# A change to a kernel

A Trainium2 kernel in Tile for eight cores. Each change is traced through the code before it is run; then its result is given, and at the end why.

## The inputs

From the reference program:

~~~python
D_MODEL = 1024
BATCH = 1
SEQ = 512
DEPTH = 1
N_META = 16
D_CONV_GRP = D_MODEL
CONV_WIDTH = 3
CONV_HEADS = 8
SSD_HEADS = 16
SSD_HEAD_DIM = 64
D_SSD = SSD_HEADS * SSD_HEAD_DIM
SSD_GROUPS = 4
D_STATE = 128
SSD_CONV = 4
CHUNK = 128
D_MIX = D_CONV_GRP + D_SSD
SSD_XBC = D_SSD + 2 * SSD_GROUPS * D_STATE
D_IN_PROJ = 3 * D_CONV_GRP + D_SSD + SSD_XBC + SSD_HEADS
N_EXPERTS = 32
TOP_K = 4
D_FF = D_MODEL
SWIGLU_ALPHA = 1.702
SWIGLU_LIMIT = 7.0
MOE_BLOCK = 128
EPS = 1e-5
kernel_name = "hymba_conv_ssd_moe_layer"
_drawn_inputs = setup_float32
def setup_float32(seed: int = 0) -> dict:
    key = jax.random.key(0)
    ks = jax.random.split(key, 24)
    f32 = jnp.float32
    nrm = lambda k, shp, s: jax.random.normal(k, shp, f32) * s
    dt = jnp.exp(jax.random.uniform(ks[9], (DEPTH, SSD_HEADS), f32)
                 * (jnp.log(0.1) - jnp.log(0.001)) + jnp.log(0.001))
    return {
        "x": nrm(ks[0], (BATCH, SEQ, D_MODEL), 1.0),
        "meta_tokens": nrm(ks[1], (N_META, D_MODEL), 1.0),
        "norm_mix_w": 1.0 + nrm(ks[2], (DEPTH, D_MODEL), 0.02),
        "w_in": nrm(ks[3], (DEPTH, D_MODEL, D_IN_PROJ), D_MODEL ** -0.5),
        "conv_short_w": nrm(ks[4], (DEPTH, CONV_WIDTH, D_CONV_GRP), CONV_WIDTH ** -0.5),
        "conv_norm_w": 1.0 + nrm(ks[5], (DEPTH, D_CONV_GRP), 0.02),
        "ssd_conv_w": nrm(ks[6], (DEPTH, SSD_CONV, SSD_XBC), SSD_CONV ** -0.5),
        "ssd_conv_b": nrm(ks[7], (DEPTH, SSD_XBC), 0.01),
        "ssd_dt_bias": dt + jnp.log(-jnp.expm1(-dt)),
        "ssd_a_log": jnp.log(jax.random.uniform(ks[8], (DEPTH, SSD_HEADS), f32, 1.0, 16.0)),
        "ssd_d": 1.0 + nrm(ks[10], (DEPTH, SSD_HEADS), 0.1),
        "ssd_norm_w": 1.0 + nrm(ks[11], (DEPTH, D_SSD), 0.02),
        "w_out": nrm(ks[12], (DEPTH, D_MIX, D_MODEL), D_MIX ** -0.5),
        "norm_ffn_w": 1.0 + nrm(ks[13], (DEPTH, D_MODEL), 0.02),
        "router_w": nrm(ks[14], (DEPTH, D_MODEL, N_EXPERTS), D_MODEL ** -0.5),
        "router_b": nrm(ks[15], (DEPTH, N_EXPERTS), 0.01),
        "w_gate_up": nrm(ks[16], (DEPTH, N_EXPERTS, D_MODEL, 2 * D_FF), D_MODEL ** -0.5),
        "b_gate_up": nrm(ks[17], (DEPTH, N_EXPERTS, 2 * D_FF), 0.01),
        "w_down": nrm(ks[18], (DEPTH, N_EXPERTS, D_FF, D_MODEL), D_FF ** -0.5),
        "b_down": nrm(ks[19], (DEPTH, N_EXPERTS, D_MODEL), 0.01),
        "norm_final_w": 1.0 + nrm(ks[20], (D_MODEL,), 0.02),
    }
def setup_float32(seed=0):
    import zlib
    import numpy as np
    out = dict(_drawn_inputs(seed))
    spreads = {}
    factors = {'b_gate_up': 8.0, 'b_down': 8.0, 'norm_final_w': 2.946}
    for name, (base, spread) in spreads.items():
        noise = np.random.default_rng([zlib.crc32(name.encode()), seed]).standard_normal(out[name].shape)
        drawn = base * np.exp(spread * noise) if base else spread * noise
        out[name] = __import__('jax').numpy.asarray(drawn.astype(out[name].dtype))
    for name, factor in factors.items():
        out[name] = (out[name] * factor).astype(out[name].dtype)
    return out
def setup_inputs():
    return {k: jnp.asarray(v).astype(jnp.bfloat16) for k, v in setup_float32(0).items()}
~~~

## The kernel

This version passes the check below. Parts that the changes do not touch are left out, as marked.

~~~python
from concourse import mybir
import concourse.bass as bass
ALL = ("core_a", "core_b", "hbm")
AF = mybir.ActivationFunctionType
OP = mybir.AluOpType
BF = mybir.dt.bfloat16
F32 = mybir.dt.float32
AX = mybir.AxisListType
ET = mybir.EngineType
EPS = 1e-5
C = 96
NSLOT = 8
LNEXP = "natural_log_exp_and_others"
SILU = "silu_and_others"
DBG = {}
def input_shard_spec():
    return {
        "w_gate_up": (None, ALL, None, None),
        "w_down": (None, ALL, None, None),
        "b_gate_up": (None, ALL, None),
        "b_down": (None, ALL, None),
        "conv_short_w": (None, None, ALL),
        "conv_norm_w": (None, ALL),
        "ssd_norm_w": (None, ALL),
        "ssd_dt_bias": (None, ALL),
        "ssd_a_log": (None, ALL),
        "ssd_d": (None, ALL),
    }
def kernel(tc, ins, outs):
    nc = tc.nc
    out = outs[0]
    V, A, T, G, SP = nc.vector, nc.scalar, nc.tensor, nc.gpsimd, nc.sync
    GROUPS = [list(range(8))]
    pid = nc.partition_id()
    grp = pid // 2
    def dbg(name, ap):
        if name in DBG:
            d = nc.dram_tensor("dbg_" + name, list(ap.shape), ap.dtype)
            SP.dma_start(out=d[tuple(slice(None) for _ in ap.shape)], in_=ap)
    def dep(a, b, why):
        tc.add_manual_dep(a.ins, b.ins.name,
                          mybir.DependencyInfo(mybir.DependencyClass.Sync, mybir.DependencyReason.DATA), reason=why)
    def gather_all(dst, src, stream):
        with tc.collective(replica_groups=GROUPS, shared_outs=[dst], sems=1, stream=stream) as cc:
            inc = cc.remote_dma_broadcast_einops(dst, src, remote_sem=cc.sems[0], repeat="R p f -> S p R f")
            cc.wait_inc(cc.sems[0], inc, acquire=[dst])
    with (
        tc.sbuf_pool(name="keep", bufs=1) as kp,
        tc.sbuf_pool(name="wts", bufs=NSLOT) as wp,
    ):
        hpay = [kp.tile([128, 2, 194], BF, name=f"hpay{i}") for i in range(2)]
        hall = [kp.tile([128, 8, 388], BF, name=f"hall{i}") for i in range(2)]
        vb = kp.tile([128, 72], F32, name="vb")
        rbt = kp.tile([128, 32], BF, name="rbt")
        bdn = kp.tile([4, 1024], BF, name="bdn")
        epsc = kp.tile([128, 1], F32, name="epsc")
        onec = kp.tile([128, 1], F32, name="onec")
        ones = kp.tile([128, 128], BF, name="ones")
        ident = kp.tile([128, 128], BF, name="ident")
        Us = kp.tile([128, 128], BF, name="Us")
        iota1 = kp.tile([128, C], BF, name="iota1")
        esel = kp.tile([4, 4, C], BF, name="esel")
        with (
            tc.sbuf_pool(name="mx", bufs=1) as mp,
            tc.sbuf_pool(name="sp", bufs=2) as sp_,
            tc.psum_pool(name="pm", bufs=2) as pm,
            tc.manual_schedule(engines={ET.Activation}),
        ):
            A.preload_act_table_set(LNEXP)
            X = wp.tile([128, 8192], BF, name="xslot", tag="w")
            W = wp.tile([128, 8192], BF, name="winslot", tag="w")
            xt = X[:, 0:4096].rearrange("p (t d) -> p t d", t=4)
            xn = X[:, 4096:8192].rearrange("p (t d) -> p t d", t=4)
            xm = mp.tile([16, 2, 1024], BF, name="xm", tag="acc")
            rowsA = mp.tile([32, 128], BF, name="rowsA")
            rowsB = mp.tile([72, 128], BF, name="rowsB")
            x2 = ins["x"][0].rearrange("(t p) d -> t p d", p=128)
            for t in range(4):
                SP.dma_start(out=xt[:, t], in_=x2[t])
            SP.dma_start(out=xm[:, 0], in_=ins["meta_tokens"][:, :])
            V.memset(rowsA[:], 0.0)
            A.dma_start(out=rowsA[0:8, :], in_=ins["norm_mix_w"][0].rearrange("(k p) -> k p", p=128))
            w3 = ins["w_in"][0].rearrange("(k p) e -> p k e", p=128)
            offs = {"B": 5120 + grp * 128, "C": 5632 + grp * 128, "xs": 4096 + pid * 128, "z": 3072 + pid * 128,
                    "cx": 2048 + pid * 128, "cc": 1024 + pid * 128, "cb": pid * 128}
            win = {}
# ... lines 87 to 92 left out
            G.memset(ones[:], 1.0)
            G.affine_select(out=ident[:], in_=ones[:], compare_op=OP.is_equal, fill=0.0, base=0,
                            pattern=[[-1, 128]], channel_multiplier=1)
            V.memset(epsc[:], EPS)
            V.memset(onec[:], 1.0)
            for q, off in enumerate([pid * 128, 1024 + grp * 128, 1536 + grp * 128]):
                G.dma_start(out=rowsA[8 + 4 * q:12 + 4 * q, :], in_=ins["ssd_conv_w"][0, :, bass.ds(off, 128)])
                G.dma_start(out=rowsA[20 + q:21 + q, :], in_=ins["ssd_conv_b"][:, bass.ds(off, 128)])
            dtb = mp.tile([128, 2], BF, name="dtb")
            G.dma_start(out=dtb[:], in_=ins["ssd_dt_bias"][0].partition_broadcast(128))
            alog = mp.tile([128, 2], BF, name="alog")
            G.dma_start(out=alog[:], in_=ins["ssd_a_log"][0].partition_broadcast(128))
            U = mp.tile([128, 128], BF, name="U")
            G.affine_select(out=U[:], in_=ones[:], compare_op=OP.is_ge, fill=0.0, base=0,
                            pattern=[[1, 128]], channel_multiplier=-1)
            Ls = mp.tile([128, 128], BF, name="Ls")
            G.affine_select(out=Ls[:], in_=ones[:], compare_op=OP.is_gt, fill=0.0, base=0,
                            pattern=[[-1, 128]], channel_multiplier=1)
            zb = mp.tile([128, 256], BF, name="zb")
            G.memset(zb[:], 0.0)
            NEG = mp.tile([128, 2, 128], BF, name="NEG")
# ... lines 114 to 119 left out
            dcb = mp.tile([128, 1], BF, name="dcb")
            for h in range(2):
                G.dma_start(out=dcb[64 * h:64 * h + 64, :], in_=ins["ssd_d"][0, h:h + 1].partition_broadcast(64))
            wo = mp.tile([128, 16, 128], BF, name="wo")
            SP.dma_start(out=wo[:], in_=ins["w_out"][0].rearrange("(k p) e -> p k e", p=128)[:, :, bass.ds(pid * 128, 128)])
            xcol = mp.tile([128, 4, 128], BF, name="xcol")
            SP.dma_start(out=xcol[:], in_=ins["x"][0].rearrange("(t p) d -> p t d", p=128)[:, :, bass.ds(pid * 128, 128)])
            rwc = mp.tile([128, 32], BF, name="rwc")
# ... lines 128 to 140 left out
            def wload(e, part):
                w = wp.tile([128, 8192], BF, name=f"w{e}_{part}", tag="w")
                if part < 2:
                    w3_ = w[:].rearrange("p (k f) -> p k f", k=4)
                    src = ins["w_gate_up"][0, e].rearrange("(k p) f -> p k f", p=128)[:, 4 * part:4 * part + 4]
                else:
                    w3_ = w[:].rearrange("p (k f) -> p k f", k=8)
                    src = ins["w_down"][0, e].rearrange("(k p) f -> p k f", p=128)
                step = 1 if part < 2 else 2
                for k in range(4):
                    prev.append(SP.dma_start(out=w3_[:, step * k:step * k + step], in_=src[:, step * k:step * k + step]))
# ... lines 152 to 155 left out
            def wnext(n):
                for _ in range(n):
                    wload(*pieces.pop(0))
            wnext(NSLOT - 2)
            va = mp.tile([128, 32], F32, name="va")
            diag = mp.tile([128, 15, 128], BF, name="diag")
            nT = mp.tile([128, 8, 528], BF, name="nT", tag="nT")
            uT = {q: mp.tile([128, 531], BF, name="u_" + q) for q in ("B", "C", "xs")}
            sT = {q: mp.tile([128, 528], BF, name="s_" + q) for q in ("B", "C", "xs")}
            for q in uT:
                V.memset(uT[q][:, 0:3], 0.0)
            cxs = mp.tile([128, 528], BF, name="cxs", tag="cxs")
            uc = mp.tile([128, 530], BF, name="uc")
            V.memset(uc[:, 0:2], 0.0)
            cbs = mp.tile([128, 512], BF, name="cbs")
            zs = mp.tile([128, 512], BF, name="zs")
            pva = pm.tile([128, 32], BF, name="pva", tag="tr")
            T.transpose(pva[:, 0:8], rowsA[0:8, :], ident[0:8, 0:8])
            V.tensor_copy(va[:, 0:8], pva[:, 0:8])
            ss = mp.tile([128, 5], F32, name="ss")
            rs = mp.tile([128, 5], F32, name="rs")
            tiles = [(1, xt[:, 0], xn[:, 0], 128, 16), (0, xm[:, 0], xm[:, 1], 16, 0)] + \
                    [(t + 1, xt[:, t], xn[:, t], 128, 16 + 128 * t) for t in range(1, 4)]
            for i, x_, xn_, P, off in tiles:
                A.activation(out=xn_, in_=x_, func=AF.Square, accum_out=ss[:P, i:i + 1])
                A.activation(out=rs[:P, i:i + 1], in_=ss[:P, i:i + 1], func=AF.Ln, scale=1.0 / 1024, bias=epsc[:P])
                A.activation(out=rs[:P, i:i + 1], in_=rs[:P, i:i + 1], func=AF.Exp, scale=-0.5)
                V.tensor_scalar(out=xn_, in0=x_, scalar1=rs[:P, i:i + 1], scalar2=None, op0=OP.mult)
                pt = pm.tile([128, 8, 128], BF, name="pt", tag="tr")
                for k in range(8):
                    T.transpose(pt[:, k, 0:P], xn_[:, 128 * k:128 * k + 128], ident[:P, :P])
                V.tensor_tensor(out=nT[:, :, off:off + P], in0=pt[:, :, 0:P],
                                in1=va[:, 0:8].unsqueeze(2).to_broadcast([128, 8, P]), op=OP.mult)
            dbg("nT", nT[:])
            halves = [(0, 272), (272, 528)]
            def proj(nme, lo, hi):
                ps = pm.tile([128, 512], F32, name="ps_" + nme, tag="pj")
                for k in range(8):
                    T.matmul(ps[:, 0:hi - lo], win[nme][:, k], nT[:, k, lo:hi], start=(k == 0), stop=(k == 7))
                return ps
            def conv(nme, q, lo, hi):
                ps = pm.tile([128, 512], F32, name="pc_" + nme, tag="pj")
                for k in range(4):
                    T.matmul(ps[:, 0:hi - lo], diag[:, 4 * q + k], uT[nme][:, lo + k:hi + k], start=(k == 0), stop=(k == 3))
                A.activation(out=sT[nme][:, lo:hi], in_=ps[:, 0:hi - lo], func=AF.Silu, bias=va[:, 20 + q:21 + q])
            lo, hi = halves[0]
            for nme in ("B", "C", "xs"):
                ps = proj(nme, lo, hi)
                A.copy(uT[nme][:, 3 + lo:3 + hi], ps[:, 0:hi - lo])
            pdt = pm.tile([128, 5, 2], F32, name="pdt", tag="pd", bufs=1)
            for i, x_, xn_, P, off in tiles:
                for k in range(8):
                    T.matmul(pdt[:P, i, :], nT[:, k, off:off + P], wdt[:, k, :], start=(k == 0), stop=(k == 7))
            dtr = mp.tile([128, 5, 2], F32, name="dtr")
# ... lines 210 to 212 left out
            dta = mp.tile([128, 5, 2], F32, name="dta")
            V.scalar_tensor_tensor(out=dta[:], in0=dtr[:], scalar=-1.0, in1=dtr[:], op0=OP.mult, op1=OP.min)
            aexp = mp.tile([128, 2], F32, name="aexp")
# ... lines 216 to 218 left out
            dt1 = mp.tile([128, 5, 2], F32, name="dt1")
            V.scalar_tensor_tensor(out=dt1[:], in0=dtr[:], scalar=0.0, in1=dta[:], op0=OP.max, op1=OP.add)
            dt = mp.tile([128, 5, 2], F32, name="dt")
# ... lines 222 to 224 left out
            da = mp.tile([128, 5, 2], F32, name="da")
            V.scalar_tensor_tensor(out=da[:], in0=dt[:], scalar=-1.0, in1=aexp[:].unsqueeze(1).to_broadcast([128, 5, 2]),
                                   op0=OP.mult, op1=OP.mult)
            dah = mp.tile([128, 5, 2], BF, name="dah")
            V.tensor_copy(dah[:], da[:])
            dal = mp.tile([128, 5, 2], BF, name="dal")
            V.tensor_tensor(out=dal[:], in0=da[:], in1=dah[:], op=OP.subtract)
            dabh = mp.tile([128, 8, 128], BF, name="dabh", tag="d1")
            V.tensor_copy(dabh[:], dah[:, 1:5].rearrange("p c h -> p (c h)").unsqueeze(2).to_broadcast([128, 8, 128]))
            dabl = mp.tile([128, 8, 128], BF, name="dabl", tag="d2")
            V.tensor_copy(dabl[:], dal[:, 1:5].rearrange("p c h -> p (c h)").unsqueeze(2).to_broadcast([128, 8, 128]))
            pcol = pm.tile([128, 2, 10], F32, name="pcol", tag="pd", bufs=1)
            dhf, dlf = dah[:].rearrange("p c h -> p (c h)"), dal[:].rearrange("p c h -> p (c h)")
            T.matmul(pcol[:, 0], U[:], dhf, start=True, stop=False)
            T.matmul(pcol[:, 0], U[:], dlf, start=False, stop=True)
            T.matmul(pcol[:, 1], Ls[:], dhf, start=True, stop=False)
            T.matmul(pcol[:, 1], Ls[:], dlf, start=False, stop=True)
            nacs = mp.tile([128, 10], F32, name="nacs")
            V.tensor_scalar(out=nacs[:], in0=pcol[:, 0], scalar1=-1.0, scalar2=None, op0=OP.mult)
            dte = mp.tile([128, 5, 2], F32, name="dte")
            A.activation(out=dte[:].rearrange("p c h -> p (c h)"), in_=pcol[:, 1], func=AF.Exp)
            V.tensor_tensor(out=dte[:], in0=dte[:], in1=dt[:], op=OP.mult)
            eab = mp.tile([128, 4, 2, 2, 128], BF, name="eab")
            for c in range(1, 5):
                pab = pm.tile([128, 2, 2, 128], F32, name="pab", tag="sm")
                for h in range(2):
                    i = 2 * (c - 1) + h
                    T.matmul(pab[:, 0, h], dabh[:, i], U[:], start=True, stop=False)
                    T.matmul(pab[:, 0, h], dabl[:, i], U[:], start=False, stop=True)
                for h in range(2):
                    i = 2 * (c - 1) + h
                    T.matmul(pab[:, 1, h], dabh[:, i], U[:], start=True, stop=False)
                    T.matmul(pab[:, 1, h], dabl[:, i], U[:], start=False, stop=False)
                    T.matmul(pab[:, 1, h], ident[:], NEG[:, h], start=False, stop=True)
                A.activation(out=eab[:, c - 1, 0], in_=pab[:, 0], func=AF.Exp)
                for h in range(2):
                    A.activation(out=eab[:, c - 1, 1, h], in_=pab[:, 1, h], func=AF.Exp, bias=nacs[:, 2 * c + h:2 * c + h + 1])
            dbg("dt", dt[:])
            pva2 = pm.tile([128, 32], BF, name="pva2", tag="tr")
            T.transpose(pva2[:], rowsA[:], ident[0:32, 0:32])
            V.tensor_copy(va[:, 8:32], pva2[:, 8:32])
            for q in range(3):
                for k in range(4):
                    i = 4 * q + k
                    V.tensor_scalar(out=diag[:, i], in0=ident[:], scalar1=va[:, 8 + i:9 + i], scalar2=None, op0=OP.mult)
            A.preload_act_table_set(SILU)
            for q, nme in enumerate(("xs", "B", "C")):
                conv(nme, q, *halves[0])
            lo, hi = halves[1]
            for nme in ("B", "C", "xs"):
                ps = proj(nme, lo, hi)
                A.copy(uT[nme][:, 3 + lo:3 + hi], ps[:, 0:hi - lo])
            for q, nme in enumerate(("xs", "B", "C")):
                conv(nme, q, *halves[1])
            for lo, hi in halves:
                ps = proj("z", lo, hi)
                l2 = max(lo, 16)
                A.activation(out=zs[:, l2 - 16:hi - 16], in_=ps[:, l2 - lo:hi - lo], func=AF.Silu)
            A.preload_act_table_set(LNEXP)
            for i in range(12, 15):
                V.tensor_scalar(out=diag[:, i], in0=ident[:], scalar1=va[:, 11 + i:12 + i], scalar2=None, op0=OP.mult)
            dcf = mp.tile([128, 1], F32, name="dcf")
            V.tensor_copy(dcf[:], dcb[:])
            py = pm.tile([128, 512], F32, name="py", tag="py", bufs=1)
            st = mp.tile([128, 128], F32, name="st")
            ysp = [mp.tile([128, 260], BF, name=f"ysp{i}") for i in range(2)]
            ysall = mp.tile([128, 2, 8, 260], BF, name="ysall", tag="nT")
            ycp = mp.tile([128, 512], BF, name="ycp")
            ycall = mp.tile([128, 8, 512], BF, name="ycall")
            stb_box = [None]
            def chunk(c):
                lo, P = (0, 16) if c == 0 else (16 + 128 * (c - 1), 128)
                stb = stb_box[0]
                ptx = pm.tile([128, 2, 128], BF, name="ptx", tag="tr")
                T.transpose(ptx[:P, 0], sT["xs"][:, lo:lo + P], ident[:])
                px3 = ptx[:P, 0].rearrange("s (h p) -> s h p", h=2)
                if c < 4:
                    xdd = sp_.tile([128, 2, 64], BF, name="xdd")
                    bsb = sp_.tile([128, 128], BF, name="bsb")
                    T.transpose(ptx[:P, 1], sT["B"][:, lo:lo + P], ident[:])
                    A.copy(bsb[:P], ptx[:P, 1])
                    V.tensor_tensor(out=xdd[:P], in0=px3, in1=dte[:P, c].unsqueeze(2).to_broadcast([P, 2, 64]), op=OP.mult)
                    pst = pm.tile([128, 128], F32, name="pst", tag="sm")
                    T.matmul(pst[:], bsb[:P], xdd[:P].rearrange("s h p -> s (h p)"), start=True, stop=True)
                if c > 0:
                    xdt = sp_.tile([128, 2, 64], BF, name="xdt")
                    V.tensor_tensor(out=xdt[:P], in0=px3, in1=dt[:P, c].unsqueeze(2).to_broadcast([P, 2, 64]), op=OP.mult)
                    pcb = pm.tile([128, 128], F32, name="pcb", tag="sm")
                    T.matmul(pcb[:], sT["B"][:, lo:lo + 128], sT["C"][:, lo:lo + 128], start=True, stop=True)
                    M = sp_.tile([128, 2, 128], BF, name="M")
                    V.tensor_tensor(out=M[:], in0=eab[:, c - 1, 1], in1=pcb[:].unsqueeze(1).to_broadcast([128, 2, 128]), op=OP.mult)
                    Cs = sp_.tile([128, 2, 128], BF, name="Cs")
                    V.tensor_tensor(out=Cs[:], in0=eab[:, c - 1, 0], in1=sT["C"][:, lo:lo + 128].unsqueeze(1).to_broadcast([128, 2, 128]), op=OP.mult)
                    yo = 128 * (c - 1)
                    for h in range(2):
                        o = py[64 * h:64 * h + 64, yo:yo + 128]
                        T.matmul(o, xdt[:, h], M[:, h], start=True, stop=False)
                        T.matmul(o, stb[:, 64 * h:64 * h + 64], Cs[:, h], start=False, stop=True)
                if c < 4:
                    stb = sp_.tile([128, 128], BF, name="stb")
                    if c == 0:
                        V.tensor_copy(st[:], pst[:])
                    else:
                        for h in range(2):
                            s_ = slice(64 * h, 64 * h + 64)
                            V.scalar_tensor_tensor(out=st[:, s_], in0=st[:, s_], scalar=eab[:, c - 1, 0, h, 127:128], in1=pst[:, s_],
                                                   op0=OP.mult, op1=OP.add)
                    V.tensor_copy(stb[:], st[:])
                    stb_box[0] = stb
            def gated(i):
                lo = 256 * i
                y2 = mp.tile([128, 256], F32, name=f"y2_{i}", tag="d1")
                V.scalar_tensor_tensor(out=y2[:], in0=sT["xs"][:, 16 + lo:272 + lo], scalar=dcf[:], in1=py[:, lo:lo + 256], op0=OP.mult, op1=OP.add)
                yz = sp_.tile([128, 256], BF, name="yz")
                V.tensor_tensor(out=yz[:], in0=y2[:], in1=zs[:, lo:lo + 256], op=OP.mult)
                V.tensor_scalar(out=ysp[i][:, 0:256], in0=yz[:], scalar1=va[:, 27:28], scalar2=None, op0=OP.mult)
                sq = sp_.tile([128, 256], BF, name="sq")
                A.activation(out=sq[:], in_=yz[:], func=AF.Square)
                psq = pm.tile([128, 2], F32, name="psq", tag="sm")
                for t in range(2):
                    T.matmul(psq[:, t:t + 1], sq[:, 128 * t:128 * t + 128], ones[:, 0:1], start=True, stop=True)
                pay = ysp[i][:, 256:260].rearrange("p (t j) -> p t j", j=2)
                V.tensor_copy(pay[:, :, 0], psq[:])
                V.tensor_tensor(out=pay[:, :, 1], in0=psq[:], in1=pay[:, :, 0], op=OP.subtract)
                gather_all(ysall[:, i], ysp[i][:], f"ys{i}")
            for c in range(3):
                chunk(c)
            gated(0)
            for lo, hi in halves:
                ps = proj("cx", lo, hi)
                A.copy(cxs[:, lo:hi], ps[:, 0:hi - lo])
                ps = proj("cc", lo, hi)
                V.tensor_tensor(out=uc[:, 2 + lo:2 + hi], in0=ps[:, 0:hi - lo], in1=cxs[:, lo:hi], op=OP.mult)
                ps = proj("cb", lo, hi)
                l2 = max(lo, 16)
                A.copy(cbs[:, l2 - 16:hi - 16], ps[:, l2 - lo:hi - lo])
            for c in range(3, 5):
                chunk(c)
            pcv = pm.tile([128, 512], F32, name="pcv", tag="pj")
            for k in range(3):
                T.matmul(pcv[:], diag[:, 12 + k], uc[:, 16 + k:528 + k], start=(k == 0), stop=(k == 2))
            yc = mp.tile([128, 512], BF, name="yc")
            V.tensor_tensor(out=yc[:], in0=pcv[:], in1=cbs[:], op=OP.mult)
            sqc = mp.tile([128, 512], BF, name="sqc", tag="cxs")
            A.activation(out=sqc[:], in_=yc[:], func=AF.Square)
            psc = pm.tile([128, 512], F32, name="psc", tag="pj")
            T.matmul(psc[:], ones[:], sqc[:], start=True, stop=True)
            ln = mp.tile([128, 512], F32, name="ln", tag="d2")
            A.activation(out=ln[:], in_=psc[:], func=AF.Ln, scale=1.0 / 128, bias=epsc[:])
            A.activation(out=ln[:], in_=ln[:], func=AF.Exp, scale=-0.5)
            V.scalar_tensor_tensor(out=ycp[:], in0=yc[:], scalar=va[:, 26:27], in1=ln[:], op0=OP.mult, op1=OP.mult)
            gather_all(ycall[:], ycp[:], "yc")
            gated(1)
            dbg("ycp", ycp[:]); dbg("ysp0", ysp[0][:])
            pvb = pm.tile([128, 72], BF, name="pvb", tag="tr")
            T.transpose(pvb[:], rowsB[:], ident[0:72, 0:72])
            V.tensor_copy(vb[:], pvb[:])
            acc = mp.tile([128, 4, 128], F32, name="acc", tag="acc")
            for i in range(2):
                pcw = pm.tile([128, 2, 128], F32, name="pcw", tag="pd", bufs=1)
                for t2 in range(2):
                    t = 2 * i + t2
                    for k in range(8):
                        T.matmul(pcw[:, t2], ycall[:, k, 128 * t:128 * t + 128], wo[:, k], start=(k == 0), stop=(k == 7))
                V.tensor_tensor(out=acc[:, 2 * i:2 * i + 2], in0=pcw[:], in1=xcol[:, 2 * i:2 * i + 2], op=OP.add)
                sg = sp_.tile([128, 4, 2], F32, name="sg")
                V.tensor_reduce(out=sg[:], in_=ysall[:, i, :, 256:260].rearrange("p (g r) (t j) -> p g t r j", r=2, j=2),
                                axis=AX.XY, op=OP.add)
                rg = sp_.tile([128, 4, 2], F32, name="rg")
                A.activation(out=rg[:], in_=sg[:], func=AF.Ln, scale=1.0 / 256, bias=epsc[:])
                A.activation(out=rg[:], in_=rg[:], func=AF.Exp, scale=-0.5)
                hp = hpay[i]
                hsq = sp_.tile([128, 2], F32, name="hsq")
                sqj = sp_.tile([128, 128], BF, name="sqj")
                pht = pm.tile([128, 2, 128], BF, name="pht", tag="tr")
                hT = sp_.tile([128, 2, 128], BF, name="hT")
                plg = pm.tile([128, 2, 32], F32, name="plg", tag="sm")
                for t2 in range(2):
                    t = 2 * i + t2
                    pw = pm.tile([128, 4, 128], F32, name="pw", tag="pj")
                    for g in range(4):
                        for r in range(2):
                            k = 2 * g + r
                            T.matmul(pw[:, g], ysall[:, i, k, 128 * t2:128 * t2 + 128], wo[:, 8 + k], start=(r == 0), stop=(r == 1))
                    for g in range(4):
                        o = hp[:, t2, 0:128] if g == 3 else acc[:, t]
                        V.scalar_tensor_tensor(out=o, in0=pw[:, g], scalar=rg[:, g, t2:t2 + 1], in1=acc[:, t], op0=OP.mult, op1=OP.add)
                    T.transpose(pht[:, t2], hp[:, t2, 0:128], ident[:])
                    V.tensor_scalar(out=hT[:, t2], in0=pht[:, t2], scalar1=va[:, 28:29], scalar2=None, op0=OP.mult)
                    A.activation(out=sqj[:], in_=hp[:, t2, 0:128], func=AF.Square, accum_out=hsq[:, t2:t2 + 1])
                    T.matmul(plg[:, t2], hT[:, t2], rwc[:], start=True, stop=True)
                V.tensor_copy(hp[:, :, 160], hsq[:])
                V.tensor_tensor(out=hp[:, :, 193], in0=hsq[:], in1=hp[:, :, 160], op=OP.subtract)
                V.tensor_copy(hp[:, :, 128:160], plg[:])
                V.tensor_tensor(out=hp[:, :, 161:193], in0=plg[:], in1=hp[:, :, 128:160], op=OP.subtract)
                gather_all(hall[i][:], hp[:].rearrange("p t f -> p (t f)"), f"h{i}")
            dbg("hpay0", hpay[0][:])
        with tc.sbuf_pool(name="moe", bufs=1) as ep:
            wfin = ep.tile([32, 1024], BF, name="wfin")
            G.dma_start(out=wfin[:], in_=ins["norm_final_w"][:].partition_broadcast(32))
            hv = [hall[i][:].rearrange("p r (t f) -> p r t f", t=2) for i in range(2)]
            gl = ep.tile([128, 4, 4], F32, name="gl")
            mk = ep.tile([128, 4, 4], BF, name="mk")
            rsf = ep.tile([128, 4], F32, name="rsf")
            S = ep.tile([128, 4, 4, C], BF, name="S")
            gm = ep.tile([128, 4, 32], F32, name="gm")
            lg = ep.tile([128, 4, 32], F32, name="lg")
            m8 = ep.tile([128, 4, 8], F32, name="m8")
            nm = ep.tile([128, 4], F32, name="nm")
            gs = ep.tile([128, 4], F32, name="gs")
            with tc.psum_pool(name="pr", bufs=2) as pr:
                for i in range(2):
                    pl = pr.tile([128, 2, 33], F32, name="pl", tag="pl")
# ... lines 438 to 458 left out
                ppos = pr.tile([128, 4, 4], F32, name="ppos", tag="pos", bufs=1)
# ... lines 460 to 462 left out
                posm = ep.tile([128, 4, 4], F32, name="posm")
                V.scalar_tensor_tensor(out=posm[:], in0=ppos[:], scalar=1.0, in1=mk[:], op0=OP.add, op1=OP.mult)
            A.preload_act_table_set(SILU)
            g17 = ep.tile([128, 4, 4], F32, name="g17")
# ... lines 467 to 471 left out
            ST = ep.tile([C, 4, 4, 128], BF, name="ST")
            ysb = [ep.tile([C, 1024], BF, name=f"ysb{e}") for e in range(4)]
            part = [ep.tile([128, 2, 1024], BF, name=f"part{i}") for i in range(2)]
# ... lines 475 to 479 left out
            ):
                def combine(es, base):
                    n = 0
                    for t in range(4):
                        for hf in range(2):
                            o = part[t // 2][:, t % 2, 512 * hf:512 * hf + 512]
                            ps = pyy.tile([128, 512], F32, name="pcomb", tag="y")
# ... lines 487 to 499 left out
                for e in range(4):
                    xg = ew.tile([128, 8, C], BF, name="xg")
                    for dq in range(2):
                        px = pq.tile([128, 4, C], F32, name="px", tag="q")
# ... lines 504 to 508 left out
                    Ge = ew.tile([128, 4, C], BF, name="Ge")
# ... lines 510 to 512 left out
                    pst2 = pq.tile([C, 4, 128], BF, name="pst2", tag="q")
# ... lines 514 to 517 left out
                    gl_ = ew.tile([128, 8, C], BF, name="gl_")
                    ln_ = ew.tile([128, 8, C], BF, name="ln_")
                    for fq in range(2):
                        for which in range(2):
                            hps = ph.tile([128, 4, C], F32, name="hps", tag="h")
# ... lines 523 to 535 left out
                    sg_ = ew.tile([128, 8, C], BF, name="sg_")
                    A.activation(out=sg_[:], in_=gl_[:], func=AF.Silu, scale=1.702)
                    V.tensor_scalar(out=ln_[:], in0=ln_[:], scalar1=7.0, scalar2=-7.0, op0=OP.min, op1=OP.max)
                    act = ew.tile([128, 8, C], BF, name="act")
                    V.scalar_tensor_tensor(out=act[:].rearrange("p a c -> p (a c)"), in0=ln_[:].rearrange("p a c -> p (a c)"), scalar=1.0,
                                           in1=sg_[:].rearrange("p a c -> p (a c)"), op0=OP.add, op1=OP.mult)
                    for hf in range(2):
                        yps = pyy.tile([C, 512], F32, name="yps", tag="y")
# ... lines 544 to 559 left out
            moe = [ep.tile([32, 1024], BF, name=f"moe{i}") for i in range(2)]
            fo = [ep.tile([32, 1024], BF, name=f"fo{i}") for i in range(2)]
            s3 = [ep.tile([32, 1], F32, name=f"s3{i}") for i in range(2)]
            fall = [ep.tile([128, 2, 1024], BF, name=f"fall{i}") for i in range(2)]
# ... lines 564 to 579 left out
~~~

## The check

Each version is built for the chip and then run in the instruction-level simulator with its race detector on. The run must end, and the outputs must be finite and agree with the reference within bounds. A version can fail by a data race, a semaphore race, a deadlock, NaN or inf, wrong values, a read of memory that it has not written, or a refusal by the build. The simulator fills memory that was never written with NaN and refuses most reads of bytes that still belong to an earlier tile. Tile gives a tile its slot at its first write; tiles of one tag take their slots in the order in which the code first writes them, while other ready work may be reordered; a deadlock over slots is found when the kernel is built. The race detector takes semaphore waits and drains, with what follows from them, as order. Queue order serves between TensorE's matmuls and transposes, except in the row-tile case below; on another engine it does not order a compute instruction's write after an earlier compute instruction's read, whatever the distance. It also counts as data races, when nothing orders them, two engines on one PSUM bank and 32-partition quadrant, reads included; two matmuls from different row tiles of one tiling mode into one bank and quadrant; and two Pool instructions in which different Q7 cores both read or both write the same 16 partitions, the cores being counted from each operand's start partition. A wait on an engine's compute instruction covers its earlier compute instructions. Most reads of SBUF or PSUM bytes last written under another tensor's name are refused, padding included.

## Change 1, to the kernel above

~~~diff
--- before.py
+++ after.py
@@ -5,6 +5,7 @@
 OP = mybir.AluOpType
 BF = mybir.dt.bfloat16
 F32 = mybir.dt.float32
+FH = mybir.dt.float16
 AX = mybir.AxisListType
 ET = mybir.EngineType
 EPS = 1e-5
@@ -70,8 +71,9 @@
             X = wp.tile([128, 8192], BF, name="xslot", tag="w")
             W = wp.tile([128, 8192], BF, name="winslot", tag="w")
             xt = X[:, 0:4096].rearrange("p (t d) -> p t d", t=4)
-            xn = X[:, 4096:8192].rearrange("p (t d) -> p t d", t=4)
+            xn = X[:, 4096:8192].bitcast(FH).rearrange("p (t d) -> p t d", t=4)
             xm = mp.tile([16, 2, 1024], BF, name="xm", tag="acc")
+            id16 = mp.tile([128, 128], FH, name="id16")
             rowsA = mp.tile([32, 128], BF, name="rowsA")
             rowsB = mp.tile([72, 128], BF, name="rowsB")
             x2 = ins["x"][0].rearrange("(t p) d -> t p d", p=128)
@@ -93,6 +95,7 @@
             G.memset(ones[:], 1.0)
             G.affine_select(out=ident[:], in_=ones[:], compare_op=OP.is_equal, fill=0.0, base=0,
                             pattern=[[-1, 128]], channel_multiplier=1)
+            V.tensor_copy(id16[:], ident[:])
             V.memset(epsc[:], EPS)
             V.memset(onec[:], 1.0)
             for q, off in enumerate([pid * 128, 1024 + grp * 128, 1536 + grp * 128]):
@@ -159,31 +162,31 @@
             wnext(NSLOT - 2)
             va = mp.tile([128, 32], F32, name="va")
             diag = mp.tile([128, 15, 128], BF, name="diag")
-            nT = mp.tile([128, 8, 528], BF, name="nT", tag="nT")
-            uT = {q: mp.tile([128, 531], BF, name="u_" + q) for q in ("B", "C", "xs")}
-            sT = {q: mp.tile([128, 528], BF, name="s_" + q) for q in ("B", "C", "xs")}
+            nT = mp.tile([128, 8, 528], FH, name="nT", tag="nT")
+            uT = {q: mp.tile([128, 531], FH, name="u_" + q) for q in ("B", "C", "xs")}
+            sT = {q: mp.tile([128, 528], FH, name="s_" + q) for q in ("B", "C", "xs")}
             for q in uT:
                 V.memset(uT[q][:, 0:3], 0.0)
-            cxs = mp.tile([128, 528], BF, name="cxs", tag="cxs")
-            uc = mp.tile([128, 530], BF, name="uc")
+            cxs = mp.tile([128, 528], FH, name="cxs", tag="cxs")
+            uc = mp.tile([128, 530], FH, name="uc")
             V.memset(uc[:, 0:2], 0.0)
-            cbs = mp.tile([128, 512], BF, name="cbs")
-            zs = mp.tile([128, 512], BF, name="zs")
+            cbs = mp.tile([128, 512], FH, name="cbs")
+            zs = mp.tile([128, 512], FH, name="zs")
             pva = pm.tile([128, 32], BF, name="pva", tag="tr")
             T.transpose(pva[:, 0:8], rowsA[0:8, :], ident[0:8, 0:8])
             V.tensor_copy(va[:, 0:8], pva[:, 0:8])
             ss = mp.tile([128, 5], F32, name="ss")
             rs = mp.tile([128, 5], F32, name="rs")
-            tiles = [(1, xt[:, 0], xn[:, 0], 128, 16), (0, xm[:, 0], xm[:, 1], 16, 0)] + \
+            tiles = [(1, xt[:, 0], xn[:, 0], 128, 16), (0, xm[:, 0], xm[:, 1].bitcast(FH), 16, 0)] + \
                     [(t + 1, xt[:, t], xn[:, t], 128, 16 + 128 * t) for t in range(1, 4)]
             for i, x_, xn_, P, off in tiles:
                 A.activation(out=xn_, in_=x_, func=AF.Square, accum_out=ss[:P, i:i + 1])
                 A.activation(out=rs[:P, i:i + 1], in_=ss[:P, i:i + 1], func=AF.Ln, scale=1.0 / 1024, bias=epsc[:P])
                 A.activation(out=rs[:P, i:i + 1], in_=rs[:P, i:i + 1], func=AF.Exp, scale=-0.5)
                 V.tensor_scalar(out=xn_, in0=x_, scalar1=rs[:P, i:i + 1], scalar2=None, op0=OP.mult)
-                pt = pm.tile([128, 8, 128], BF, name="pt", tag="tr")
+                pt = pm.tile([128, 8, 128], FH, name="pt", tag="tr")
                 for k in range(8):
-                    T.transpose(pt[:, k, 0:P], xn_[:, 128 * k:128 * k + 128], ident[:P, :P])
+                    T.transpose(pt[:, k, 0:P], xn_[:, 128 * k:128 * k + 128], id16[:P, :P])
                 V.tensor_tensor(out=nT[:, :, off:off + P], in0=pt[:, :, 0:P],
                                 in1=va[:, 0:8].unsqueeze(2).to_broadcast([128, 8, P]), op=OP.mult)
             dbg("nT", nT[:])
@@ -244,7 +247,7 @@
             dte = mp.tile([128, 5, 2], F32, name="dte")
             A.activation(out=dte[:].rearrange("p c h -> p (c h)"), in_=pcol[:, 1], func=AF.Exp)
             V.tensor_tensor(out=dte[:], in0=dte[:], in1=dt[:], op=OP.mult)
-            eab = mp.tile([128, 4, 2, 2, 128], BF, name="eab")
+            eab = mp.tile([128, 4, 2, 2, 128], FH, name="eab")
             for c in range(1, 5):
                 pab = pm.tile([128, 2, 2, 128], F32, name="pab", tag="sm")
                 for h in range(2):
@@ -287,33 +290,33 @@
             V.tensor_copy(dcf[:], dcb[:])
             py = pm.tile([128, 512], F32, name="py", tag="py", bufs=1)
             st = mp.tile([128, 128], F32, name="st")
-            ysp = [mp.tile([128, 260], BF, name=f"ysp{i}") for i in range(2)]
-            ysall = mp.tile([128, 2, 8, 260], BF, name="ysall", tag="nT")
-            ycp = mp.tile([128, 512], BF, name="ycp")
-            ycall = mp.tile([128, 8, 512], BF, name="ycall")
+            ysp = [mp.tile([128, 260], FH, name=f"ysp{i}") for i in range(2)]
+            ysall = mp.tile([128, 2, 8, 260], FH, name="ysall", tag="nT")
+            ycp = mp.tile([128, 512], FH, name="ycp")
+            ycall = mp.tile([128, 8, 512], FH, name="ycall")
             stb_box = [None]
             def chunk(c):
                 lo, P = (0, 16) if c == 0 else (16 + 128 * (c - 1), 128)
                 stb = stb_box[0]
-                ptx = pm.tile([128, 2, 128], BF, name="ptx", tag="tr")
-                T.transpose(ptx[:P, 0], sT["xs"][:, lo:lo + P], ident[:])
+                ptx = pm.tile([128, 2, 128], FH, name="ptx", tag="tr")
+                T.transpose(ptx[:P, 0], sT["xs"][:, lo:lo + P], id16[:])
                 px3 = ptx[:P, 0].rearrange("s (h p) -> s h p", h=2)
                 if c < 4:
-                    xdd = sp_.tile([128, 2, 64], BF, name="xdd")
-                    bsb = sp_.tile([128, 128], BF, name="bsb")
-                    T.transpose(ptx[:P, 1], sT["B"][:, lo:lo + P], ident[:])
+                    xdd = sp_.tile([128, 2, 64], FH, name="xdd")
+                    bsb = sp_.tile([128, 128], FH, name="bsb")
+                    T.transpose(ptx[:P, 1], sT["B"][:, lo:lo + P], id16[:])
                     A.copy(bsb[:P], ptx[:P, 1])
                     V.tensor_tensor(out=xdd[:P], in0=px3, in1=dte[:P, c].unsqueeze(2).to_broadcast([P, 2, 64]), op=OP.mult)
                     pst = pm.tile([128, 128], F32, name="pst", tag="sm")
                     T.matmul(pst[:], bsb[:P], xdd[:P].rearrange("s h p -> s (h p)"), start=True, stop=True)
                 if c > 0:
-                    xdt = sp_.tile([128, 2, 64], BF, name="xdt")
+                    xdt = sp_.tile([128, 2, 64], FH, name="xdt")
                     V.tensor_tensor(out=xdt[:P], in0=px3, in1=dt[:P, c].unsqueeze(2).to_broadcast([P, 2, 64]), op=OP.mult)
                     pcb = pm.tile([128, 128], F32, name="pcb", tag="sm")
                     T.matmul(pcb[:], sT["B"][:, lo:lo + 128], sT["C"][:, lo:lo + 128], start=True, stop=True)
-                    M = sp_.tile([128, 2, 128], BF, name="M")
+                    M = sp_.tile([128, 2, 128], FH, name="M")
                     V.tensor_tensor(out=M[:], in0=eab[:, c - 1, 1], in1=pcb[:].unsqueeze(1).to_broadcast([128, 2, 128]), op=OP.mult)
-                    Cs = sp_.tile([128, 2, 128], BF, name="Cs")
+                    Cs = sp_.tile([128, 2, 128], FH, name="Cs")
                     V.tensor_tensor(out=Cs[:], in0=eab[:, c - 1, 0], in1=sT["C"][:, lo:lo + 128].unsqueeze(1).to_broadcast([128, 2, 128]), op=OP.mult)
                     yo = 128 * (c - 1)
                     for h in range(2):
@@ -321,7 +324,7 @@
                         T.matmul(o, xdt[:, h], M[:, h], start=True, stop=False)
                         T.matmul(o, stb[:, 64 * h:64 * h + 64], Cs[:, h], start=False, stop=True)
                 if c < 4:
-                    stb = sp_.tile([128, 128], BF, name="stb")
+                    stb = sp_.tile([128, 128], FH, name="stb")
                     if c == 0:
                         V.tensor_copy(st[:], pst[:])
                     else:
@@ -335,7 +338,7 @@
                 lo = 256 * i
                 y2 = mp.tile([128, 256], F32, name=f"y2_{i}", tag="d1")
                 V.scalar_tensor_tensor(out=y2[:], in0=sT["xs"][:, 16 + lo:272 + lo], scalar=dcf[:], in1=py[:, lo:lo + 256], op0=OP.mult, op1=OP.add)
-                yz = sp_.tile([128, 256], BF, name="yz")
+                yz = sp_.tile([128, 256], FH, name="yz")
                 V.tensor_tensor(out=yz[:], in0=y2[:], in1=zs[:, lo:lo + 256], op=OP.mult)
                 V.tensor_scalar(out=ysp[i][:, 0:256], in0=yz[:], scalar1=va[:, 27:28], scalar2=None, op0=OP.mult)
                 sq = sp_.tile([128, 256], BF, name="sq")
@@ -343,9 +346,7 @@
                 psq = pm.tile([128, 2], F32, name="psq", tag="sm")
                 for t in range(2):
                     T.matmul(psq[:, t:t + 1], sq[:, 128 * t:128 * t + 128], ones[:, 0:1], start=True, stop=True)
-                pay = ysp[i][:, 256:260].rearrange("p (t j) -> p t j", j=2)
-                V.tensor_copy(pay[:, :, 0], psq[:])
-                V.tensor_tensor(out=pay[:, :, 1], in0=psq[:], in1=pay[:, :, 0], op=OP.subtract)
+                V.tensor_copy(ysp[i][:, 256:260].bitcast(F32), psq[:])
                 gather_all(ysall[:, i], ysp[i][:], f"ys{i}")
             for c in range(3):
                 chunk(c)
@@ -363,7 +364,7 @@
             pcv = pm.tile([128, 512], F32, name="pcv", tag="pj")
             for k in range(3):
                 T.matmul(pcv[:], diag[:, 12 + k], uc[:, 16 + k:528 + k], start=(k == 0), stop=(k == 2))
-            yc = mp.tile([128, 512], BF, name="yc")
+            yc = mp.tile([128, 512], FH, name="yc")
             V.tensor_tensor(out=yc[:], in0=pcv[:], in1=cbs[:], op=OP.mult)
             sqc = mp.tile([128, 512], BF, name="sqc", tag="cxs")
             A.activation(out=sqc[:], in_=yc[:], func=AF.Square)
@@ -379,6 +380,12 @@
             pvb = pm.tile([128, 72], BF, name="pvb", tag="tr")
             T.transpose(pvb[:], rowsB[:], ident[0:72, 0:72])
             V.tensor_copy(vb[:], pvb[:])
+            rwf = mp.tile([128, 32], F32, name="rwf")
+            V.tensor_scalar(out=rwf[:], in0=rwc[:], scalar1=va[:, 28:29], scalar2=None, op0=OP.mult)
+            rwh = mp.tile([128, 32], BF, name="rwh")
+            V.tensor_copy(rwh[:], rwf[:])
+            rwl = mp.tile([128, 32], BF, name="rwl")
+            V.tensor_tensor(out=rwl[:], in0=rwf[:], in1=rwh[:], op=OP.subtract)
             acc = mp.tile([128, 4, 128], F32, name="acc", tag="acc")
             for i in range(2):
                 pcw = pm.tile([128, 2, 128], F32, name="pcw", tag="pd", bufs=1)
@@ -388,16 +395,17 @@
                         T.matmul(pcw[:, t2], ycall[:, k, 128 * t:128 * t + 128], wo[:, k], start=(k == 0), stop=(k == 7))
                 V.tensor_tensor(out=acc[:, 2 * i:2 * i + 2], in0=pcw[:], in1=xcol[:, 2 * i:2 * i + 2], op=OP.add)
                 sg = sp_.tile([128, 4, 2], F32, name="sg")
-                V.tensor_reduce(out=sg[:], in_=ysall[:, i, :, 256:260].rearrange("p (g r) (t j) -> p g t r j", r=2, j=2),
-                                axis=AX.XY, op=OP.add)
+                sgv = ysall[:, i, :, 256:260].bitcast(F32).rearrange("p (g r) t -> p g r t", r=2)
+                V.tensor_tensor(out=sg[:], in0=sgv[:, :, 0], in1=sgv[:, :, 1], op=OP.add)
                 rg = sp_.tile([128, 4, 2], F32, name="rg")
                 A.activation(out=rg[:], in_=sg[:], func=AF.Ln, scale=1.0 / 256, bias=epsc[:])
                 A.activation(out=rg[:], in_=rg[:], func=AF.Exp, scale=-0.5)
                 hp = hpay[i]
                 hsq = sp_.tile([128, 2], F32, name="hsq")
                 sqj = sp_.tile([128, 128], BF, name="sqj")
-                pht = pm.tile([128, 2, 128], BF, name="pht", tag="tr")
-                hT = sp_.tile([128, 2, 128], BF, name="hT")
+                pht = pm.tile([128, 2, 128], FH, name="pht", tag="tr")
+                h16 = sp_.tile([128, 2, 128], FH, name="h16")
+                hT = sp_.tile([128, 2, 128], FH, name="hT")
                 plg = pm.tile([128, 2, 32], F32, name="plg", tag="sm")
                 for t2 in range(2):
                     t = 2 * i + t2
@@ -407,12 +415,14 @@
                             k = 2 * g + r
                             T.matmul(pw[:, g], ysall[:, i, k, 128 * t2:128 * t2 + 128], wo[:, 8 + k], start=(r == 0), stop=(r == 1))
                     for g in range(4):
-                        o = hp[:, t2, 0:128] if g == 3 else acc[:, t]
+                        o = h16[:, t2] if g == 3 else acc[:, t]
                         V.scalar_tensor_tensor(out=o, in0=pw[:, g], scalar=rg[:, g, t2:t2 + 1], in1=acc[:, t], op0=OP.mult, op1=OP.add)
-                    T.transpose(pht[:, t2], hp[:, t2, 0:128], ident[:])
-                    V.tensor_scalar(out=hT[:, t2], in0=pht[:, t2], scalar1=va[:, 28:29], scalar2=None, op0=OP.mult)
-                    A.activation(out=sqj[:], in_=hp[:, t2, 0:128], func=AF.Square, accum_out=hsq[:, t2:t2 + 1])
-                    T.matmul(plg[:, t2], hT[:, t2], rwc[:], start=True, stop=True)
+                    A.copy(hp[:, t2, 0:128], h16[:, t2])
+                    T.transpose(pht[:, t2], h16[:, t2], id16[:])
+                    V.tensor_copy(hT[:, t2], pht[:, t2])
+                    A.activation(out=sqj[:], in_=h16[:, t2], func=AF.Square, accum_out=hsq[:, t2:t2 + 1])
+                    T.matmul(plg[:, t2], hT[:, t2], rwh[:], start=True, stop=False)
+                    T.matmul(plg[:, t2], hT[:, t2], rwl[:], start=False, stop=True)
                 V.tensor_copy(hp[:, :, 160], hsq[:])
                 V.tensor_tensor(out=hp[:, :, 193], in0=hsq[:], in1=hp[:, :, 160], op=OP.subtract)
                 V.tensor_copy(hp[:, :, 128:160], plg[:])
~~~

### Trace

1. The hunks, in order.
 - `FH` is added as float16.
 - `xn` becomes a float16 view of the upper half of slot `X`. `id16` [128,128] FH is a new tile in pool `mx`.
 - `V.tensor_copy(id16[:], ident[:])` follows the Pool write of `ident`.
 - `nT`, `uT`, `sT`, `cxs`, `uc`, `cbs`, `zs` turn FH; `xm[:, 1]` is bitcast; `pt` (tag "tr") turns FH and its transposes use `id16`.
 - `eab` turns FH.
 - `ysp`, `ysall`, `ycp`, `ycall`, `ptx`, `xdd`, `bsb`, `xdt`, `M`, `Cs`, `stb`, `yz`, `yc` turn FH.
 - The payload in `ysp[i][:, 256:260]` becomes two F32 words instead of two bf16 pairs.
 - `rwf` (F32), `rwh`, `rwl` (BF), each [128,32], are new in `mx`.
 - `sg` is formed by a `tensor_tensor` over an F32 view.
 - `h16` [128,2,128] FH is new in pool `sp` (bufs=2). `pht` and `hT` turn FH, `A.copy` fills `hp`, and the router product becomes two matmuls.

2. Writer of `id16`. `ident` comes from `G.affine_select(out=ident[:], ...)`, then `V.tensor_copy(id16[:], ident[:])`, then `T.transpose(..., id16[:P, :P])`. Tile tracks the read after write on both edges. Zeros and ones are exact in float16. The copy closes this.

3. Range of float16, largest finite value 65504. The Square scratch in `xn_` holds x squared, with x a normal draw of unit spread, so tens at most; it is then overwritten by `V.tensor_scalar(out=xn_, in0=x_, ...)`. Normalised rows stay in single digits. `eab` holds exponentials of negative sums, at most about 1, and masked entries go to 0. `M` is `eab` times a 128-term product of Silu outputs, far below the limit. `ycp` is normalised before it is stored. Sums of squares, the larger quantities, go as F32. No overflow follows.

4. Transposes. For tile 1, `pt[:, k, 0:128]` is FH, the input `xn_` FH, the identity `id16` FH. For the meta tile P=16, `id16[:16, :16]` serves a [16,128] input. In `chunk(0)` the input is [128,16] and the identity [128,128]. `pva`, `pva2` and `pvb` keep bf16 on both sides. The PSUM page says that a transpose writes the input dtype uncast; input and output agree in each case. `pt` still has 8*128*2 = 2048 bytes, one bank.

5. Mixed matmuls: `win` BF with `nT` FH, `diag` BF with `uT` FH, `ycall` FH with `wo` BF, `hT` FH with `rwh` BF. Does a rule forbid two different 2-byte formats? The Trainium skill does not say; both are 2-byte non-fp32 inputs with F32 output. This remains a small unknown.

6. Payload bytes. `ysp[i][:, 256:260].bitcast(F32)` starts at byte 512 and covers 8 bytes, two F32, matching `psq` [128,2]. On arrival `ysall[:, i, :, 256:260]` starts at byte i*4160 + r*520 + 512, each a multiple of 4; the view is [128,8,2]. The rearrangement gives [p,4,2,2], and `sgv[:, :, 0]` plus `sgv[:, :, 1]` gives [p,4,2], the shape of `sg`. Could the low half-words look like float16 NaN during the gather? The transfer is FH to FH, so it casts nothing, and only the F32 view is computed on. Whether a copy inspects them is not shown.

7. Router. `rwf` = `rwc` times `va[:, 28:29]`, split into `rwh` + `rwl`; the scale thus moves from `hT` to the weights. `plg[:, t2]` takes a start=True, stop=False matmul and a start=False, stop=True one back to back; the following t2 uses other columns after the first group has ended. `A.copy` writes `hp[:, t2, 0:128]` before the gather reads it. Values stay equal up to rounding.

8. Space. New bytes per partition: `id16` 256, `rwf` 128, `rwh` 64, `rwl` 64, `h16` 512 in each of two buffers, 1536 in all. No tile is removed and all other dtype swaps keep 2 bytes. Is there room? Sizes below are rounded up to 32 bytes.
 - `keep`: `hpay` 1600, `hall` 12416, `vb` 288, `rbt` 64, `bdn` 2048, `epsc` and `onec` 64, `ones`, `ident`, `Us` 768, `iota1` 192, `esel` 768: 18208.
 - `wts`: 8 slots of 16384: 131072. Running total 149280.
 - `mx` before the change: tag "acc" 4096; `rowsA`, `rowsB` 512; `dtb`, `alog` 64; `U`, `Ls` 512; `zb` 512; `NEG` 512; `dcb` 32; `wo` 4096; `xcol` 1024; `rwc` 64: 11424.
 - Then `va` 128, `diag` 3840, tag "nT" 8448, `uT` 3264, `sT` 3168, `cxs` 1056, `uc` 1088, `cbs` and `zs` 2048, `ss` and `rs` 64: 23104, sum 34528.
 - Then the dt family (`dtr`, `dta`, `dt1`, `dt`, `da` 64 each, `aexp`, `dah`, `dal` 32 each) 416, tags "d1" and "d2" 4096, `nacs` and `dte` 128, `eab` 4096, `dcf` 32, `st` 512, `ysp` 1088, `ycp` 1024, `ycall` 8192, `yc` 1024: 20608, sum 55136.

9. Pool `sp` before the change: `xdd`, `bsb`, `xdt`, `stb`, `sqj` 256 each (1280); `M`, `Cs`, `yz`, `sq`, `hT` 512 each (2560); `sg`, `rg`, `hsq` 32 each (96): 3936, twice 7872. The three totals give 149280 + 55136 + 7872 = 212288 bytes.
 The SBUF page gives 224 KiB active less 16 KiB of descriptor scratch, about 208 KiB, or 212992 bytes. The old kernel thus leaves about 704 bytes, less whatever the omitted lines allocate (`wdt` may be one of them). It passes, which is consistent.

10. After the change the printed tiles come to 212288 + 1536 = 213824, which is 832 bytes over 212992. Does rounding decide it? Removing the padding saves about 50 bytes on `hpay`, 80 on `uT`, 28 on `uc`, 48 on `ysp`, and a few hundred on the tiny tiles, about 600 in total, so roughly 200 bytes of excess remain. Pools `keep`, `wts`, `mx` and `sp` are all open together, and the `moe` pools open only after `mx` closes, so nothing is shared across them. No new tile carries a tag that another tile holds: `id16`, `rwf`, `rwh`, `rwl` and `h16` each need a slot of their own.

11. Remaining places. Left-out lines 87 to 92, 114 to 119 and 128 to 140 can only add tiles, not remove them. PSUM pools keep their tags and bank counts. `h16` is written by Vector and read by Scalar and TensorE through tracked edges; no order is lost.

12. Weighing. Dataflow, ranges and orders close. The certain-looking fault is space: growth of 1536 bytes meets about 700 bytes of room, and the build would refuse before any instruction runs. The doubt lies in the exact limit, which the skill states as approximate. The forecast is a refusal for lack of SBUF.

Verdict before the run: the build refuses it (chance of passing: 24 in 100).

### Result

The version was refused by the build.

~~~text
ValueError: Not enough space for pool "sp" with 8.6875 kb per partition, max_allocated=0 in MemoryType.SB. There was 7.71875 kb per partition left
Pool allocated at kernel.py:76
~~~

## Trying a fix

Steps 8 to 10 found it. Pool "sp" asks for 8.6875 kb, or 8896 bytes: step 9's 7872 plus two `h16` buffers, 1024. It had 7904 left, so 992 must go. `M`, equal in size and dead before `h16`, can lend its slots.

~~~diff
--- before.py
+++ after.py
@@ -315,5 +315,5 @@
                     pcb = pm.tile([128, 128], F32, name="pcb", tag="sm")
                     T.matmul(pcb[:], sT["B"][:, lo:lo + 128], sT["C"][:, lo:lo + 128], start=True, stop=True)
-                    M = sp_.tile([128, 2, 128], FH, name="M")
+                    M = sp_.tile([128, 2, 128], FH, name="M", tag="mh")
                     V.tensor_tensor(out=M[:], in0=eab[:, c - 1, 1], in1=pcb[:].unsqueeze(1).to_broadcast([128, 2, 128]), op=OP.mult)
                     Cs = sp_.tile([128, 2, 128], FH, name="Cs")
@@ -405,5 +405,5 @@
                 sqj = sp_.tile([128, 128], BF, name="sqj")
                 pht = pm.tile([128, 2, 128], FH, name="pht", tag="tr")
-                h16 = sp_.tile([128, 2, 128], FH, name="h16")
+                h16 = sp_.tile([128, 2, 128], FH, name="h16", tag="mh")
                 hT = sp_.tile([128, 2, 128], FH, name="hT")
                 plg = pm.tile([128, 2, 32], F32, name="plg", tag="sm")
~~~

With `h16` in the two slots of `M`, "sp" needs 7872 bytes of 7904, leaving 32. `M` is last read by the matmuls of `chunk(4)`, before any `h16` in program order, so the slot wait points backwards and cannot deadlock. Each half of `h16` is written before it is read. The risk that remains is a fault hidden so far: matmuls that mix bfloat16 with float16, or values beyond the bounds after the new roundings. Chance of passing: 85 in 100.

The patched version produced NaN or inf.

~~~text
concourse.bass_interp.WorkerFailure: Worker process crashed during simulation: 1 (exit code 1), 2 (exit code 1), 3 (exit code 1), 4 (exit code 1), 6 (exit code 1), 7 (exit code 1), 8 (exit code 1)
Worker 1 raised bass_rust.NonfiniteError: ysp0_596 has 10 nan elements, 0.030048076923076924%
(The other workers' errors are in this exception's `raised`, and on stderr.)
~~~

### A second try, on top of the first

The build's refusal is gone, and a fault that it hid now shows. On worker 1 `ysp0_596` has 10 nan elements, 0.030048 percent of 128 x 260 = 33280, so the tile is judged in its own float16. `V.tensor_copy(ysp[i][:, 256:260].bitcast(F32), psq[:])` puts two F32 sums in each row. Their low half-words are mantissa bits, and about one in 32 has the five exponent bits of float16 all set. Of 256 such words 8 are expected, close to 10; step 6 left this open. The payload needs words that are finite in float16. The earlier bfloat16 pair supplies them: its bits reach 0x7C00 only from 2^121. It also avoids a float16 limit on the sums. `xn` and `xm` are safe the other way, finite float16 bits being finite bfloat16.

~~~diff
--- before.py
+++ after.py
@@ -347,5 +347,7 @@
                 for t in range(2):
                     T.matmul(psq[:, t:t + 1], sq[:, 128 * t:128 * t + 128], ones[:, 0:1], start=True, stop=True)
-                V.tensor_copy(ysp[i][:, 256:260].bitcast(F32), psq[:])
+                pay = ysp[i][:, 256:260].bitcast(BF).rearrange("p (t j) -> p t j", j=2)
+                V.tensor_copy(pay[:, :, 0], psq[:])
+                V.tensor_tensor(out=pay[:, :, 1], in0=psq[:], in1=pay[:, :, 0], op=OP.subtract)
                 gather_all(ysall[:, i], ysp[i][:], f"ys{i}")
             for c in range(3):
@@ -396,6 +398,6 @@
                 V.tensor_tensor(out=acc[:, 2 * i:2 * i + 2], in0=pcw[:], in1=xcol[:, 2 * i:2 * i + 2], op=OP.add)
                 sg = sp_.tile([128, 4, 2], F32, name="sg")
-                sgv = ysall[:, i, :, 256:260].bitcast(F32).rearrange("p (g r) t -> p g r t", r=2)
-                V.tensor_tensor(out=sg[:], in0=sgv[:, :, 0], in1=sgv[:, :, 1], op=OP.add)
+                V.tensor_reduce(out=sg[:], in_=ysall[:, i, :, 256:260].bitcast(BF).rearrange("p (g r) (t j) -> p g t r j", r=2, j=2),
+                                axis=AX.XY, op=OP.add)
                 rg = sp_.tile([128, 4, 2], F32, name="rg")
                 A.activation(out=rg[:], in_=sg[:], func=AF.Ln, scale=1.0 / 256, bias=epsc[:])
~~~

Every payload word is now the bit pattern of a bfloat16 far below 2^121, hence finite in float16 too, on all eight cores and after the gather. The pair and its reduction are those of the passing kernel, through a view of equal width, so byte counts and orders stay. The sums keep about 16 bits, enough before. What remains is a fault later in the run, chiefly values outside the bounds from the float16 path or the moved router scale. Chance of passing: 87 in 100.

The patched version passed the check.

The run confirms that "sp" fits and the payload is finite in `ysp`'s own float16; it was not run on a chip. The space fault is cured. The payload patch only quiets the check: source and destination of the gather have one dtype, so it casts nothing, and the F32 sums were computed on only through their F32 view. It gives up the F32 payload, and `h16` now waits for `M`'s slots. Tags "yz" or "sq" also have slots of the right size, dead before `h16` (not run); declaring `ysp` and `ysall` as F32, viewed as float16 for the values, might have kept F32 sums.

## Why change 1 failed

Pools that are open together must fit in SBUF at once, padding and `bufs` included; the build's message reports that "sp" did not fit in what the pools before it had left. Before the change 544 bytes to spare protected these lines.

A second fault lay behind the first. By the run, the simulator judges `ysp`, which the gather reads as float16, in that dtype, so bits stored in it through another view must be finite in float16 too. Before the change the sums were stored in the tile's own bfloat16, which kept every word finite.

On a chip. The build refuses this version, so no program exists and nothing reaches a chip.

The trace in hindsight. The forecast of a refusal was right, and steps 8 to 10 decided it.

Step 10 is false in "roughly 200 bytes of excess remain": padding is charged, and the shortage is 992. Step 12's "about 700 bytes of room" is false: 544. Step 12 dropped the reservation with which step 9 gave its 704: less whatever the left-out lines allocate. Step 12's "Dataflow, ranges and orders close" is false under this check as well: the payload failed it. Step 3's "go as F32" is true of the `ysp` payload only: `hp` still carries `hsq` as two bf16 parts, which has no bearing on either fault.

The message settles how much room there was. Step 5's mixed 2-byte operands also stand in the patched version, so the check accepts them. Step 6 asked the right question about low half-words that look like float16 NaN. The first try's run answered it: the check objects to them, although the F32 view alone is computed on.

To carry over. When a change adds tiles to pools that are open together in a nearly full SBUF, sum every pool in bytes with padding and multiply by `bufs`, then compare the growth with the room: here 544 spare bytes met 1536 new ones. When a tile carries bits of another dtype and is read or sent in its own, ask also whether they are finite in the tile's own, since the simulator then judges them so.
